# A change to a kernel

A Trainium2 kernel in Tile for eight cores. Each change is traced through the code before it is run; then its result is given, and at the end why.

## The inputs

From the reference program:

~~~python
D_MODEL = 1024
BATCH = 1
SEQ = 1024
DEPTH = 1
N_META = 16
D_MIX = D_MODEL
D_ATTN = D_MIX // 2
D_CONV = D_MIX - D_ATTN
ATTN_HEADS = 4
HEAD_DIM = D_ATTN // (2 * ATTN_HEADS)
V_HEAD_DIM = 2 * HEAD_DIM
ROPE_DIM = HEAD_DIM // 4
ROPE_THETA = 500000.0
CONV_WIDTH = 31
D_FF = 4 * D_MODEL
Q_BLOCK = 128
EPS = 1e-6
N_Q_COLS = ATTN_HEADS * 2 * HEAD_DIM
N_K_COLS = ATTN_HEADS * 2 * HEAD_DIM
N_V_COLS = ATTN_HEADS * V_HEAD_DIM
N_C_COLS = 2 * D_CONV
D_IN = N_Q_COLS + N_K_COLS + N_V_COLS + N_C_COLS
kernel_name = "hymba_diffattn_conformer_hybrid"
_drawn_inputs = setup_float32
def setup_float32(seed: int = 0) -> dict:
    key = jax.random.key(0)
    ks = jax.random.split(key, 20)
    f = jnp.float32
    n = lambda k, shape, s: (jax.random.normal(k, shape, f) * s).astype(f)
    return {
        "x": n(ks[0], (BATCH, SEQ, D_MODEL), 1.0),
        "meta_tokens": n(ks[1], (N_META, D_MODEL), 1.0),
        "norm1_gain": 1.0 + n(ks[2], (DEPTH, D_MODEL), 0.02),
        "w_in": n(ks[3], (DEPTH, D_MODEL, D_IN), D_MODEL ** -0.5),
        "q_norm_gain": 1.0 + n(ks[4], (DEPTH, HEAD_DIM), 0.02),
        "k_norm_gain": 1.0 + n(ks[5], (DEPTH, HEAD_DIM), 0.02),
        "lambda_q1": n(ks[6], (DEPTH, HEAD_DIM), 0.1),
        "lambda_k1": n(ks[7], (DEPTH, HEAD_DIM), 0.1),
        "lambda_q2": n(ks[8], (DEPTH, HEAD_DIM), 0.1),
        "lambda_k2": n(ks[9], (DEPTH, HEAD_DIM), 0.1),
        "subln_gain": 1.0 + n(ks[10], (DEPTH, V_HEAD_DIM), 0.02),
        "conv_w": n(ks[11], (DEPTH, CONV_WIDTH, D_CONV), CONV_WIDTH ** -0.5),
        "conv_b": n(ks[12], (DEPTH, D_CONV), 0.02),
        "conv_ln_gain": 1.0 + n(ks[13], (DEPTH, D_CONV), 0.02),
        "conv_ln_bias": n(ks[14], (DEPTH, D_CONV), 0.02),
        "w_out": n(ks[15], (DEPTH, D_MIX, D_MODEL), D_MIX ** -0.5),
        "norm2_gain": 1.0 + n(ks[16], (DEPTH, D_MODEL), 0.02),
        "w_up": n(ks[17], (DEPTH, D_MODEL, D_FF), D_MODEL ** -0.5),
        "w_down": n(ks[18], (DEPTH, D_FF, D_MODEL), D_FF ** -0.5),
    }
def setup_float32(seed=0):
    import zlib
    import numpy as np
    out = dict(_drawn_inputs(seed))
    spreads = {}
    factors = {'norm1_gain': 2.851,
     'q_norm_gain': 6.126,
     'k_norm_gain': 5.251,
     'lambda_q1': 4.294,
     'lambda_k2': 8.0,
     'subln_gain': 5.054,
     'conv_b': 4.123,
     'conv_ln_gain': 6.486,
     'conv_ln_bias': 7.658,
     'norm2_gain': 3.51}
    for name, (base, spread) in spreads.items():
        noise = np.random.default_rng([zlib.crc32(name.encode()), seed]).standard_normal(out[name].shape)
        drawn = base * np.exp(spread * noise) if base else spread * noise
        out[name] = __import__('jax').numpy.asarray(drawn.astype(out[name].dtype))
    for name, factor in factors.items():
        out[name] = (out[name] * factor).astype(out[name].dtype)
    return out
def setup_inputs():
    return {k: jnp.asarray(v).astype(jnp.bfloat16) for k, v in setup_float32(0).items()}
~~~

## The kernel

This version passes the check below.

~~~python
import contextlib
import numpy as np
from concourse import bass, mybir
from concourse.libnrt import PhysicalAddress, get_dma_mask_from_physical, logical_to_physical_core_id
from concourse.masks import make_identity
AF = mybir.ActivationFunctionType
ALU = mybir.AluOpType
AX = mybir.AxisListType
BF = mybir.dt.bfloat16
F32 = mybir.dt.float32
CORES = ("core_a", "core_b", "hbm")
GROUPS = [list(range(8))]
EPS = 1e-6
NM = 16
LAM_INIT = 0.2
PIECES = ((0, 320), (320, 320), (640, 256), (896, 128))
def input_shard_spec():
    return {
        "x": (None, CORES, None),
        "conv_w": (None, None, CORES),
        "conv_b": (None, CORES),
        "w_up": (None, None, "hbm"),
        "w_down": (None, "hbm", None),
    }
def tables():
    inv = (500000.0 ** (-np.arange(0, 16, 2, dtype=np.float32) / 16.0)).astype(np.float32)
    q = np.arange(128)
    tok = 4 * (q % 32) + q // 32
    pos = np.stack([NM + 128 * t + tok for t in range(8)] + [q], axis=1).astype(np.float32)
    ang = (pos[:, :, None] * inv[None, None, :]).astype(np.float32)
    c, s = np.cos(ang), np.sin(ang)
    rope = np.stack([np.concatenate([c, c], -1), np.concatenate([-s, s], -1)], axis=1).reshape(128, 288)
    mask = np.where(tok[None, :] <= tok[:, None], 0.0, -1e30)
    return rope.astype(np.float32), mask.astype(np.float32)
def kernel(tc, ins, outs):
    nc = tc.nc
    out = outs[0]
    with contextlib.ExitStack() as outer:
        keep = outer.enter_context(tc.sbuf_pool(name="keep", bufs=1))
        work = outer.enter_context(tc.sbuf_pool(name="work", bufs=3))
        wide = outer.enter_context(tc.sbuf_pool(name="wide", bufs=2))
        pb = outer.enter_context(tc.psum_pool(name="pb", bufs=4))
        ptp = outer.enter_context(tc.psum_pool(name="ptp", bufs=2))
        pms = outer.enter_context(tc.psum_pool(name="pms", bufs=1))
        def otile(shape, dt=F32):
            return pms.tile(shape, dt, name="po", tag="po")
        def qtile(shape, dt=F32):
            return pms.tile(shape, dt, name="pq", tag="pq")
        def big(shape, dt=F32):
            return pb.tile(shape, dt, name="big", tag="big")
        xa = [keep.tile([128, 8, 2, 128], BF, name=f"xa{j}") for j in range(4)]
        crecv = keep.tile([128, 8, 64], BF, name="crecv")
        orecv = keep.tile([128, 8, 128], BF, name="orecv")
        h2P = keep.tile([128, 8, 128], BF, name="h2P")
        precv = [keep.tile([128, n], BF, name=f"precv{i}") for i, (_, n) in enumerate(PIECES)]
        alls = [keep.tile([128, 8, n], BF, name=f"all{i}") for i, (_, n) in enumerate(PIECES)]
        shared = [t[:] for t in (*xa, crecv, orecv, h2P, *precv, *alls)]
        cc = outer.enter_context(tc.collective(replica_groups=GROUPS, shared_outs=shared, sems=len(shared)))
        sem = dict(zip(["x0", "x1", "x2", "x3", "c", "o", "h", "p0", "p1", "p2", "p3", "f0", "f1", "f2", "f3"], cc.sems))
        outer.enter_context(tc.manual_schedule())
        nc.scalar.preload_act_table_set("natural_log_exp_and_others")
        xp = keep.tile([128, 1024], BF, name="xp")
        nc.sync.dma_start(out=xp[:], in_=ins["x"][0].rearrange("(j p) d -> p j d", p=4))
        n1 = keep.tile([8, 128], BF, name="n1")
        nc.scalar.dma_start(out=n1[:], in_=ins["norm1_gain"].rearrange("o (c p) -> (o c) p", p=128))
        pid = nc.sync.partition_id()
        w = keep.tile([128, 8, 384], BF, name="w")
        wi = ins["w_in"][0].rearrange("(k p) f -> p k f", p=128)
        head = nc.sync.snap((pid // 2) * 128)
        own = nc.sync.snap(pid * 64)
        for lo, n, src in ((0, 64, own), (64, 64, own + 512), (128, 128, head + 1024), (256, 64, own + 1536), (320, 64, own + 2048)):
            nc.sync.dma_start(out=w[:, :, lo:lo + n], in_=wi[:, :, bass.ds(src, n)])
        rope_np, mask_np = tables()
        tab = keep.tile([128, 2, 9, 16], F32, name="tab")
        nc.sync.dma_start(out=tab[:].rearrange("p a t f -> p (a t f)"), in_=nc.inline_tensor(rope_np, name="rope_table")[:])
        xm = keep.tile([NM, 1024], BF, name="xm")
        nc.scalar.dma_start(out=xm[:], in_=ins["meta_tokens"][:, :])
        ident = keep.tile([128, 128], BF, name="ident")
        make_identity(nc, ident[:])
        cw = keep.tile([32, 64], BF, name="cw")
        nc.gpsimd.dma_start(out=cw[0:31, :], in_=ins["conv_w"][0])
        nc.gpsimd.dma_start(out=cw[31:32, :], in_=ins["conv_b"][:, :])
        anti = keep.tile([32, 32], BF, name="anti")
        nc.gpsimd.memset(anti[:], 0.0)
        nc.gpsimd.affine_select(out=anti[:, 0:31], in_=anti[:, 0:31], compare_op=ALU.not_equal, fill=1.0,
                                base=-30, pattern=[[1, 31]], channel_multiplier=1)
        nc.gpsimd.affine_select(out=anti[:, 31:32], in_=anti[:, 31:32], compare_op=ALU.not_equal, fill=1.0,
                                base=-31, pattern=[[1, 1]], channel_multiplier=1)
        grow = keep.tile([128, 2, 64], BF, name="grow")
        nc.gpsimd.dma_start(out=grow[:, 0, :], in_=ins["q_norm_gain"][:, :].to_broadcast([128, 64]))
        nc.gpsimd.dma_start(out=grow[:, 1, :], in_=ins["k_norm_gain"][:, :].to_broadcast([128, 64]))
        vec = keep.tile([32, 128], BF, name="vec")
        nc.gpsimd.memset(vec[:], 0.0)
        heat = keep.tile([128, 512], BF, name="heat")
        nc.vector.memset(heat[:], 0.0)
        eps = keep.tile([128, 1], F32, name="eps")
        nc.vector.memset(eps[:], EPS)
        hT = keep.tile([128, 2, 8 + 4 + 256], BF, name="hT")
        nc.vector.memset(hT[:, :, 0:8], 0.0)
        W2 = keep.tile([128, 2, 36], BF, name="W2")
        nc.vector.memset(W2[:], 0.0)
        V = keep.tile([128, 9, 128], BF, name="V")
        nc.vector.memset(V[:, 8, :], 0.0)
        identF = keep.tile([128, 128], F32, name="identF")
        nc.vector.tensor_copy(identF[:], ident[:])
        dc = keep.tile([128, 32], BF, name="dc")
        maskp = keep.tile([NM, 4], BF, name="maskp")
        gsel = keep.tile([NM, 4], BF, name="gsel")
        with nc.allow_low_precision("sums of one nonzero 0/1 entry"):
            nc.vector.tensor_reduce(dc[:], ident[:].rearrange("q (p c) -> q c p", p=4), axis=AX.X, op=ALU.add)
            nc.vector.tensor_reduce(maskp[:], ident[0:NM, 0:NM].rearrange("q (j p) -> q p j", p=4), axis=AX.X, op=ALU.add)
            nc.vector.tensor_reduce(gsel[:], ident[0:NM, 0:NM].rearrange("q (j p) -> q j p", p=4), axis=AX.X, op=ALU.add)
        Ps = [keep.tile([128, 1024 + 128], BF, name=f"P{i}") for i in range(3)]
        for P in Ps:
            nc.gpsimd.memset(P[:], 0.0)
        def warm(n, after=None):
            dummy = qtile([128, 512])
            for _ in range(n):
                nc.tensor.matmul(dummy[:], heat[:, 0:128] if after is None else after, heat[:], start=True, stop=True)
        wo = keep.tile([128, 8, 1024], BF, name="wo")
        wu = keep.tile([128, 8, 2048], BF, name="wu")
        wd = keep.tile([128, 16, 1024], BF, name="wd")
        wo_d = ins["w_out"][0].rearrange("(c p) d -> p c d", p=128)
        wu_d = ins["w_up"][0].rearrange("(c p) f -> p c f", p=128)
        wd_d = ins["w_down"][0].rearrange("(c p) d -> p c d", p=128)
        qk = keep.tile([128, 9, 2, 128], BF, name="qk")
        osend = keep.tile([128, 8, 128], BF, name="osend")
        csend = keep.tile([128, 8, 64], BF, name="csend")
        gT = keep.tile([128, 32], F32, name="gT")
        T = keep.tile([128, 2, 36, 32], BF, name="T")
        cb = keep.tile([128, 2], F32, name="cb")
        nlam = keep.tile([128, 1], F32, name="nlam")
        xT = keep.tile([128, 8, 128], BF, name="xT")
        xmT = keep.tile([128, 8, NM], BF, name="xmT")
        junk = qk[:, 0:4].rearrange("q t a b -> q (t a b)")
        ss = keep.tile([128, 4], F32, name="ss")
        nc.scalar.activation(junk[:, 0:512], xp[:, 0:512], AF.Square, accum_out=ss[:, 0:1])
        nc.vector.scalar_tensor_tensor(junk[:, 512:], xp[:, 512:], 1.0, xp[:, 512:], op0=ALU.mult, op1=ALU.mult, accum_out=ss[:, 1:2])
        nc.vector.tensor_add(ss[:, 2:3], ss[:, 0:1], ss[:, 1:2])
        nc.scalar.activation(ss[:, 3:4], ss[:, 2:3], AF.Ln, scale=1.0 / 1024, bias=eps[:])
        rx = keep.tile([128, 1], F32, name="rx")
        nc.scalar.activation(rx[:], ss[:, 3:4], AF.Exp, scale=-0.5)
        warm(6)
        pv = qtile([128, 8], BF)
        nc.tensor.transpose(pv[:], n1[:], ident[0:8, 0:8])
        nc.vector.tensor_copy(gT[:, 0:8], pv[:])
        aT = [keep.tile([128, 16, 128], BF, name=f"aT{i}") for i in range(2)]
        xn = aT[0][:].rearrange("p f q -> p (f q)").bitcast(F32)
        incs = []
        for j in range(4):
            lo = 256 * j
            if j % 2:
                nc.scalar.activation(xn[:, lo:lo + 256], xp[:, lo:lo + 256], AF.Copy, scale=rx[:])
            else:
                nc.vector.tensor_scalar_mul(xn[:, lo:lo + 256], xp[:, lo:lo + 256], rx[:])
        for j in range(4):
            lo = 256 * j
            pxt = ptp.tile([128, 2, 128], F32, name="pt", tag="pt")
            for c in range(2):
                nc.tensor.transpose(pxt[:, c, :], xn[:, lo + 128 * c:lo + 128 * (c + 1)], identF[:])
            nc.scalar.activation(xT[:, 2 * j + 1, :], pxt[:, 1, :], AF.Copy, scale=gT[:, 2 * j + 1:2 * j + 2])
            nc.vector.tensor_scalar_mul(xT[:, 2 * j, :], pxt[:, 0, :], gT[:, 2 * j:2 * j + 1])
            incs.append(cc.remote_dma_broadcast_einops(xa[j][:], xT[:, 2 * j:2 * j + 2, :], remote_sem=sem[f"x{j}"],
                                                       repeat="R p c f -> S p R c f"))
        for j in range(4):
            cc.wait_inc(sem[f"x{j}"], incs[j], acquire=[xa[j][:]])
        nc.gpsimd.tensor_copy(wo[:, 0:1, 0:1], xa[3][:, 0, 0, 0:1].unsqueeze(1))
        warm(2)
        ssm = keep.tile([NM, 3], F32, name="ssm")
        nc.scalar.activation(junk[:NM, :], xm[:], AF.Square, accum_out=ssm[:, 0:1])
        nc.scalar.activation(ssm[:, 1:2], ssm[:, 0:1], AF.Ln, scale=1.0 / 1024, bias=eps[:NM])
        nc.scalar.activation(ssm[:, 2:3], ssm[:, 1:2], AF.Exp, scale=-0.5)
        xmn = aT[1][0:NM].rearrange("p f q -> p (f q)").bitcast(F32)
        nc.scalar.activation(xmn, xm[:], AF.Copy, scale=ssm[:, 2:3])
        cwr = keep.tile([32, 2, 4, 32], BF, name="cwr")
        nc.vector.tensor_copy(cwr[:], cw[:].rearrange("k (g c) -> k g c", g=2).unsqueeze(2).to_broadcast([32, 2, 4, 32]))
        pu = ptp.tile([128, 2, 32], F32, name="pt", tag="pt")
        for g in range(2):
            nc.tensor.matmul(pu[:, g, :], cwr[:, g].rearrange("k p c -> k (p c)"), anti[:], start=True, stop=True)
        for p in range(4):
            nc.vector.tensor_copy(W2[32 * p:32 * p + 32, :, p:p + 31], pu[32 * p:32 * p + 32, :, 0:31])
        nc.vector.tensor_copy(cb[:], pu[:, :, 31])
        for g in range(2):
            nc.vector.tensor_tensor(T[:, g], W2[:, g, :].unsqueeze(2).to_broadcast([128, 36, 32]),
                                    dc[:].unsqueeze(1).to_broadcast([128, 36, 32]), op=ALU.mult)
        nc.vector.tensor_scalar_mul(grow[:, 0, :], grow[:, 0, :], 0.125)
        def proj(t):
            acc = big([128, 512])
            for c in range(8):
                nc.tensor.matmul(acc[:, 0:384], xa[c // 2][:, t, c % 2, :], w[:, c, :], start=c == 0, stop=c == 7)
            return acc
        NF = 3
        acc = {}
        acc[8] = otile([128, 384])
        for t in range(NF):
            acc[t] = big([128, 512])
        def first(cs):
            for c in cs:
                for t in range(NF):
                    nc.tensor.matmul(acc[t][:, 0:384], xa[c // 2][:, t, c % 2, :], w[:, c, :], start=c == 0, stop=c == 7)
        warm(3)
        first(range(0, 2))
        pmt = ptp.tile([128, 8, NM], F32, name="pt", tag="pt")
        for c in range(8):
            nc.tensor.transpose(pmt[:, c, :], xmn[:, 128 * c:128 * (c + 1)], identF[:NM, :NM])
        nc.vector.tensor_tensor(xmT[:], pmt[:], gT[:, 0:8].unsqueeze(2).to_broadcast([128, 8, NM]), op=ALU.mult)
        first(range(2, 4))
        for c in range(8):
            nc.tensor.matmul(acc[8][:NM, 0:384], xmT[:, c, :], w[:, c, :], start=c == 0, stop=c == 7)
        first(range(4, 8))
        acc[NF] = proj(NF)
        for c in range(0, 8, 2):
            nc.sync.dma_start(out=wo[:, c:c + 2, :], in_=wo_d[:, c:c + 2, :])
            if c == 0:
                maskf = keep.tile([128, 128], F32, name="maskf")
                nc.sync.dma_start(out=maskf[:], in_=nc.inline_tensor(mask_np, name="mask_table")[:])
        x = keep.tile([128, 1024], BF, name="x")
        nc.sync.dma_start(out=x[:], in_=ins["x"][0])
        lrow = keep.tile([128, 4, 64], BF, name="lrow")
        for i, nm in enumerate(("lambda_q1", "lambda_q2", "lambda_k1", "lambda_k2")):
            nc.sync.dma_start(out=lrow[:, i, :], in_=ins[nm][:, :].to_broadcast([128, 64]))
        nc.sync.dma_start(out=vec[8:16, :], in_=ins["norm2_gain"].rearrange("o (c p) -> (o c) p", p=128))
        nc.sync.dma_start(out=vec[16:20, :], in_=ins["conv_ln_gain"].rearrange("o (c p) -> (o c) p", p=128))
        nc.sync.dma_start(out=vec[20:24, :], in_=ins["conv_ln_bias"].rearrange("o (c p) -> (o c) p", p=128))
        nc.sync.dma_start(out=vec[24:25, :], in_=ins["subln_gain"][:, :])
        for c in range(8):
            nc.sync.dma_start(out=wu[:, c:c + 1, :], in_=wu_d[:, c:c + 1, :])
        for c in range(0, 8, 2):
            nc.sync.dma_start(out=wd[:, c:c + 2, :], in_=wd_d[:, c:c + 2, :])
        cmask = keep.tile([128, 128], BF, name="cmask")
        nc.gpsimd.tensor_copy(cmask[:], maskf[:])
        st8, state = {}, {}
        def a1(t):
            n = NM if t == 8 else 128
            ac = acc[t]
            sq = work.tile([128, 2, 64], F32, name="sq")
            s2 = work.tile([128, 2], F32, name="s2")
            e = work.tile([128, 64], F32, name="e")
            nc.scalar.activation(sq[:n].rearrange("q a d -> q (a d)"), ac[:n, 0:128], AF.Square)
            nc.scalar.activation(e[:n], ac[:n, 320:384], AF.Exp, scale=-1.0)
            nc.scalar.activation(V[:n, t, :], ac[:n, 128:256], AF.Copy)
            nc.vector.tensor_reduce(s2[:n], sq[:n], axis=AX.X, op=ALU.add)
            nc.vector.tensor_scalar(e[:n], e[:n], 1e18, 1.0, op0=ALU.min, op1=ALU.add)
            st8[t] = (n, s2, e)
        def a2(t):
            n, s2, e = st8[t]
            f = work.tile([128, 2], F32, name="f")
            lnf = work.tile([128, 2], F32, name="lnf")
            sg = work.tile([128, 64], F32, name="sg")
            nc.scalar.activation(lnf[:n], s2[:n], AF.Ln, scale=1.0 / 64, bias=eps[:n])
            nc.scalar.activation(sg[:n], e[:n], AF.Ln)
            nc.scalar.activation(f[:n], lnf[:n], AF.Exp, scale=-0.5)
            nc.scalar.activation(sg[:n], sg[:n], AF.Exp, scale=-1.0)
            st8[t] = (n, f, sg)
        def a3(t):
            n, f, sg = st8[t]
            ac = acc[t]
            y = work.tile([128, 2, 64], F32, name="y")
            for i in range(2):
                nc.vector.scalar_tensor_tensor(y[:n, i, :], ac[:n, 64 * i:64 * i + 64], f[:n, i:i + 1], grow[:n, i, :],
                                               op0=ALU.mult, op1=ALU.mult)
            h = work.tile([128, 64], BF, name="h")
            nc.vector.tensor_mul(h[:n], ac[:n, 256:320], sg[:n])
            if t < 8:
                nc.vector.transpose(hT[:, :, 12 + 32 * t:44 + 32 * t], h[:].rearrange("q (g c) -> q g c", g=2))
            t1 = work.tile([128, 2, 16], F32, name="t1")
            t2 = work.tile([128, 2, 16], F32, name="t2")
            nc.gpsimd.tensor_tensor(t1[:n], y[:n, :, 0:16], tab[:n, 0, t].unsqueeze(1).to_broadcast([n, 2, 16]), op=ALU.mult)
            nc.gpsimd.tensor_tensor(t2[:n, :, 0:8], y[:n, :, 8:16], tab[:n, 1, t, 0:8].unsqueeze(1).to_broadcast([n, 2, 8]), op=ALU.mult)
            nc.gpsimd.tensor_tensor(t2[:n, :, 8:16], y[:n, :, 0:8], tab[:n, 1, t, 8:16].unsqueeze(1).to_broadcast([n, 2, 8]), op=ALU.mult)
            nc.gpsimd.tensor_tensor(y[:n, :, 0:16], t1[:n], t2[:n], op=ALU.add)
            a = work.tile([128, 2, 2, 64], BF, name="a")
            nc.gpsimd.tensor_copy(a[:n, 0], y[:n, 0:1, :].to_broadcast([n, 2, 64]))
            nc.gpsimd.tensor_copy(a[:n, 1, 0, :], y[:n, 1, :])
            nc.gpsimd.tensor_tensor(a[:n, 1, 1, :], y[:n, 1, :], a[:n, 1, 0, :], op=ALU.subtract)
            st8[t] = (a, h)
        def meta_h():
            h = st8[8][1]
            hx = wide.tile([NM, 2, 4, 32], BF, name="hx")
            for g in range(2):
                nc.gpsimd.tensor_tensor(hx[:, g], h[:NM, 32 * g:32 * g + 32].unsqueeze(1).to_broadcast([NM, 4, 32]),
                                        maskp[:].unsqueeze(2).to_broadcast([NM, 4, 32]), op=ALU.mult)
            ph = otile([128, 2, 4])
            for g in range(2):
                nc.tensor.matmul(ph[:, g, :], hx[:, g].rearrange("q p c -> q (p c)"), gsel[:], start=True, stop=True)
            nc.vector.tensor_copy(hT[:, :, 8:12], ph[:])
        def b(t):
            n = NM if t == 8 else 128
            a = st8[t][0]
            pqk = qtile([128, 2, 128], BF)
            for i in range(1 if t == 8 else 0, 2):
                nc.tensor.transpose(pqk[:, i, :n], a[:n, i].rearrange("q b d -> q (b d)"), ident[:n, :n])
            if t == 8:
                nc.vector.tensor_copy(qk[:, 8, 1, :n], pqk[:, 1, :n])
            else:
                nc.vector.tensor_copy(qk[:, t], pqk[:])
        def scores(t):
            n = 128 * (t + 1)
            q = qk[:, t, 0, :]
            chunks = []
            for lo in range(0, n, 512):
                m = min(512, n - lo)
                s = big([128, 512])
                last = lo + m == n
                m0 = m - 128 if last else m
                if last:
                    nc.tensor.matmul(s[:, m0:m], ident[:], cmask[:], start=True, stop=False, skip_group_check=True)
                    nc.tensor.matmul(s[:, m0:m], q, qk[:, t, 1, :], start=False, stop=True, skip_group_check=True)
                if m0:
                    nc.tensor.matmul(s[:, :m0].rearrange("p (a b) -> p a b", b=128), q, qk[:, lo // 128:(lo + m0) // 128, 1, :],
                                     start=True, stop=True, skip_group_check=True)
                chunks.append([s, lo, m, m])
            if chunks[-1][2] == 512:
                s = big([128, 512])
                chunks.append([s, n, 0, 0])
            s, lo, m, _ = chunks[-1]
            nc.tensor.matmul(s[:, m:m + NM], q, qk[:, 8, 1, 0:NM], start=True, stop=True, skip_group_check=True)
            chunks[-1][3] = m + NM
            state[t] = chunks
        def maxes(t):
            chunks = state[t]
            nch = len(chunks)
            mx = work.tile([128, 4], F32, name="mx")
            for i, (s, lo, m, tot) in enumerate(chunks):
                nc.vector.tensor_reduce(mx[:, i:i + 1], s[:, :tot], axis=AX.X, op=ALU.max, negate=True)
            if nch > 1:
                nc.vector.tensor_reduce(mx[:, 3:4], mx[:, 0:nch], axis=AX.X, op=ALU.min)
                nm = mx[:, 3:4]
            else:
                nm = mx[:, 0:1]
            state[t] = (chunks, nm)
        def probs(t):
            chunks, nm = state[t]
            P = Ps[t % 3]
            l = work.tile([128, 4], F32, name="l")
            for i, (s, lo, m, tot) in enumerate(chunks):
                nc.scalar.activation(P[:, lo:lo + tot], s[:, :tot], AF.Exp, bias=nm, accum_out=l[:, i:i + 1])
            state[t] = (P, l, len(chunks))
        def trans(t):
            n = 128 * (t + 1)
            P, l, nch = state[t]
            pt = ptp.tile([128, 8, 128], BF, name="pt", tag="pt")
            for k in range(t + 1):
                nc.tensor.transpose(pt[:, k, :], P[:, 128 * k:128 * k + 128], ident[:])
            po_t = otile([128, 192])
            pmm = po_t[:, 128:192].bitcast(BF)
            nc.tensor.transpose(pmm, P[:, n:n + 128], ident[:])
            state[t] = (pt, po_t, l, nch)
        def evac(t):
            pt, po_t, l, nch = state[t]
            PT = wide.tile([128, 8, 128], BF, name="PT")
            PM = work.tile([128, 128], BF, name="PM")
            half = (t + 1) // 2
            if half:
                nc.scalar.activation(PT[:, 0:half, :], pt[:, 0:half, :], AF.Copy)
            nc.vector.tensor_copy(PM[:], po_t[:, 128:192].bitcast(BF))
            nc.vector.tensor_copy(PT[:, half:t + 1, :], pt[:, half:t + 1, :])
            rl = work.tile([128, 1], F32, name="rl")
            if nch > 1:
                nc.vector.tensor_reduce(l[:, 3:4], l[:, 0:nch], axis=AX.X, op=ALU.add)
                nc.vector.reciprocal(rl[:], l[:, 3:4])
            else:
                nc.vector.reciprocal(rl[:], l[:, 0:1])
            state[t] = (PT, PM, po_t[:, 0:128], rl)
        def pv(t):
            PT, PM, po, rl = state[t]
            for k in range(t + 1):
                nc.tensor.matmul(po, PT[:, k, :], V[:, k, :], start=k == 0, stop=False)
            nc.tensor.matmul(po, PM[:], V[:, 8, :], start=False, stop=True)
        def send(t):
            PT, PM, po, rl = state.pop(t)
            nc.scalar.activation(osend[:, t, :], po, AF.Copy, scale=rl[:])
        a1(8)
        a2(8)
        a3(8)
        for k in range(11):
            if k < 8:
                a1(k)
            if 0 <= k - 3:
                trans(k - 3)
            if 0 <= k - 2 < 8:
                scores(k - 2)
            if 0 <= k - 3:
                evac(k - 3)
            if 0 <= k - 2 < 8:
                maxes(k - 2)
            if k < 8:
                a2(k)
                a3(k)
            if k == 0:
                meta_h()
                b(8)
            if 0 <= k - 2 < 8:
                probs(k - 2)
            if 0 <= k - 3:
                pv(k - 3)
            if k == 8:
                py = big([128, 2, 256])
                for g in range(2):
                    for d in range(9):
                        nc.tensor.matmul(py[:, g, :], T[:, g, 4 * d:4 * d + 4, :].rearrange("q p c -> q (p c)"),
                                         hT[:, g, 12 - d:12 - d + 256], start=d == 0, stop=d == 8)
                Y = keep.tile([128, 8, 2, 32], BF, name="Y")
                for g in range(2):
                    nc.scalar.activation(Y[:, :, g, :], py[:, g, :].rearrange("q (t j) -> q t j", t=8), AF.Identity, bias=cb[:, g:g + 1])
                nc.vector.transpose(csend[:].rearrange("q t c -> q (t c)"), Y[:].rearrange("q t g j -> q (t g j)"))
                cinc = cc.remote_dma_broadcast_einops(crecv[:], csend[:], remote_sem=sem["c"], rearrange="R P S F -> S P R F")
                cc.wait_inc(sem["c"], cinc, acquire=[crecv[:]])
            more = {1: 4, 2: 5, 3: 6, 5: 7}
            if k in more:
                acc[more[k]] = proj(more[k])
            if 0 <= k - 1 < 8:
                b(k - 1)
            if 0 <= k - 3:
                send(k - 3)
        pv2 = qtile([128, 32], BF)
        nc.tensor.transpose(pv2[:], vec[:], ident[:32, :32])
        nc.vector.tensor_copy(gT[:, 8:32], pv2[:, 8:32])
        nc.vector.tensor_scalar_mul(gT[:, 24:25], gT[:, 24:25], 1.0 - LAM_INIT)
        lp = work.tile([128, 2, 64], F32, name="lp")
        nc.vector.tensor_mul(lp[:], lrow[:, 0:2, :], lrow[:, 2:4, :])
        ls = work.tile([128, 2], F32, name="ls")
        nc.vector.tensor_reduce(ls[:], lp[:], axis=AX.X, op=ALU.add)
        le = work.tile([128, 2], F32, name="le")
        nc.scalar.activation(le[:], ls[:], AF.Exp)
        nc.vector.tensor_sub(nlam[:], le[:, 1:2], le[:, 0:1])
        nc.vector.tensor_scalar_add(nlam[:], nlam[:], -LAM_INIT)
        mixT = keep.tile([128, 8, 128], BF, name="mixT")
        hb = keep.tile([128, 1024], BF, name="hb")
        h2T = keep.tile([128, 8, 128], BF, name="h2T")
        r2 = keep.tile([128, 1], F32, name="r2")
        cf = crecv[:].rearrange("p r c -> p (r c)")
        st = work.tile([128, 6], F32, name="st")
        mv = work.tile([128, 2], F32, name="mv")
        rc = work.tile([128, 1], F32, name="rc")
        z = keep.tile([128, 512], BF, name="z")
        nc.vector.bn_stats(st[:], cf)
        nc.vector.bn_aggr(mv[:], st[:])
        nc.scalar.activation(rc[:], mv[:, 1:2], AF.Ln, bias=eps[:])
        nc.scalar.activation(rc[:], rc[:], AF.Exp, scale=-0.5)
        nc.vector.tensor_scalar(z[:], cf, mv[:, 0:1], rc[:], op0=ALU.subtract, op1=ALU.mult)
        pz = qtile([128, 4, 128], BF)
        for c in range(4):
            nc.tensor.transpose(pz[:, c, :], z[:, 128 * c:128 * c + 128], ident[:])
        uz = keep.tile([128, 4, 128], F32, name="uz")
        ez = keep.tile([128, 4, 128], F32, name="ez")
        for c in range(4):
            nc.vector.tensor_scalar(uz[:, c, :], pz[:, c, :], gT[:, 16 + c:17 + c], gT[:, 20 + c:21 + c], op0=ALU.mult, op1=ALU.add)
        nc.scalar.activation(ez[:], uz[:], AF.Exp, scale=-1.0)
        nc.vector.tensor_scalar(ez[:], ez[:], 1e18, 1.0, op0=ALU.min, op1=ALU.add)
        nc.scalar.activation(ez[:], ez[:], AF.Ln)
        nc.scalar.activation(ez[:], ez[:], AF.Exp, scale=-1.0)
        nc.vector.tensor_mul(mixT[:, 4:8, :].rearrange("q c (j p) -> q c p j", p=4), uz[:].rearrange("q c (p j) -> q c p j", p=4),
                             ez[:].rearrange("q c (p j) -> q c p j", p=4))
        oinc = cc.remote_dma_broadcast_einops(orecv[:], osend[:], remote_sem=sem["o"], rearrange="R P S F -> S P R F")
        cc.wait_inc(sem["o"], oinc, acquire=[orecv[:]])
        nc.gpsimd.tensor_copy(wd[:, 8:9, 0:1], orecv[:, 0, 0:1].unsqueeze(1))
        for c in range(8, 16, 2):
            nc.sync.dma_start(out=wd[:, c:c + 2, :], in_=wd_d[:, c:c + 2, :])
        pho = [big([128, 512]) for _ in range(2)]
        for n in range(2):
            nc.tensor.matmul(pho[n][:], ident[:], x[:, 512 * n:512 * n + 512], start=True, stop=False)
        for c in range(4, 8):
            for n in range(2):
                nc.tensor.matmul(pho[n][:], mixT[:, c, :], wo[:, c, 512 * n:512 * n + 512], start=False, stop=False)
        ov = orecv[:].rearrange("p (h c) v -> p h c v", c=2)
        dd = keep.tile([128, 4, 128], F32, name="dd")
        dn = keep.tile([128, 4, 128], BF, name="dn")
        s4 = work.tile([128, 4], F32, name="s4")
        l4 = work.tile([128, 4], F32, name="l4")
        pd = ptp.tile([128, 4, 128], BF, name="pt", tag="pt")
        for hh in range(4):
            nc.vector.scalar_tensor_tensor(dd[:, hh, :], ov[:, hh, 1, :], nlam[:], ov[:, hh, 0, :], op0=ALU.mult, op1=ALU.add)
            nc.scalar.activation(junk[:, 128 * hh:128 * hh + 128], dd[:, hh, :], AF.Square, accum_out=s4[:, hh:hh + 1])
        for i in range(2):
            nc.scalar.activation(l4[:, 2 * i:2 * i + 2], s4[:, 2 * i:2 * i + 2], AF.Ln, scale=1.0 / 128, bias=eps[:])
            nc.scalar.activation(l4[:, 2 * i:2 * i + 2], l4[:, 2 * i:2 * i + 2], AF.Exp, scale=-0.5)
            for hh in range(2 * i, 2 * i + 2):
                nc.vector.tensor_scalar_mul(dn[:, hh, :], dd[:, hh, :], l4[:, hh:hh + 1])
                nc.tensor.transpose(pd[:, hh, :], dn[:, hh, :], ident[:])
        warm(2, dn[:, 3, :])
        for c in range(4):
            src = pd[:, c, :].rearrange("q (p j) -> q p j", p=4)
            dst = mixT[:, c, :].rearrange("q (j p) -> q p j", p=4)
            if c % 2:
                nc.scalar.activation(dst, src, AF.Copy, scale=gT[:, 24:25])
            else:
                nc.vector.tensor_scalar_mul(dst, src, gT[:, 24:25])
        for n in range(2):
            for c in range(4):
                nc.tensor.matmul(pho[n][:], mixT[:, c, :], wo[:, c, 512 * n:512 * n + 512], start=False, stop=c == 3)
        for n in range(2):
            lo = 512 * n
            nc.vector.tensor_copy(hb[:, lo:lo + 256], pho[n][:, 0:256])
            nc.scalar.activation(hb[:, lo + 256:lo + 512], pho[n][:, 256:512], AF.Copy)
        for n in range(4):
            pt8 = ptp.tile([128, 2, 128], BF, name="pt", tag="pt")
            for i in range(2):
                c = 2 * n + i
                nc.tensor.transpose(pt8[:, i, :], hb[:, 128 * c:128 * c + 128], ident[:])
            nc.vector.tensor_scalar_mul(h2T[:, 2 * n, :], pt8[:, 0, :], gT[:, 8 + 2 * n:9 + 2 * n])
            nc.scalar.activation(h2T[:, 2 * n + 1, :], pt8[:, 1, :], AF.Copy, scale=gT[:, 9 + 2 * n:10 + 2 * n])
        def pair_send(dst, src, s):
            for arm in tc.SwitchCoreId([mybir.EngineType.Pool]):
                peer = logical_to_physical_core_id(arm.logical ^ 1, arm.node_id_4)
                pa = PhysicalAddress.from_phys(peer)
                mask = get_dma_mask_from_physical(arm.pa.phys, peer)
                assert mask == 0xFFFF
                cc.remote_dma(dst, src, remote_sem=s, dma_engine_mask=mask, pid=pa.pnc, routing_id=pa.rid)
        pair_send(h2P[:], h2T[:], sem["h"])
        cc.wait_inc(sem["h"], 16, acquire=[h2P[:]])
        sh = work.tile([128, 2], F32, name="sh")
        nc.scalar.activation(junk, hb[:], AF.Square, accum_out=sh[:, 0:1])
        nc.vector.tensor_scalar(sh[:, 1:2], sh[:, 0:1], 1.0 / 1024, EPS, op0=ALU.mult, op1=ALU.add)
        nc.vector.reciprocal(r2[:], sh[:, 1:2])
        part, fin = xp, x
        for who, src in ((0, h2T), (1, h2P)):
            for q in range(4):
                u = big([128, 4, 128])
                for f in range(4):
                    for c in range(8):
                        nc.tensor.matmul(u[:, f, :], wu[:, c, (4 * q + f) * 128:(4 * q + f + 1) * 128], src[:, c, :], start=c == 0, stop=c == 7)
                ru = wide.tile([128, 4, 128], F32, name="ru")
                nc.scalar.activation(ru[:], u[:], AF.Relu)
                nc.vector.tensor_mul(aT[who][:, 4 * q:4 * q + 4, :], ru[:], ru[:])
        def down(who, i):
            lo, n = PIECES[i]
            p = big([128, 512])
            for f in range(16):
                nc.tensor.matmul(p[:, :n], aT[who][:, f, :], wd[:, f, lo:lo + n], start=f == 0, stop=f == 15)
            return p
        def partner(i):
            lo, n = PIECES[i]
            p = down(1, i)
            nc.scalar.activation(part[:, lo:lo + n], p[:, :n], AF.Copy)
            pair_send(precv[i][:], part[:, lo:lo + n], sem[f"p{i}"])
        def recv(i):
            cc.wait_inc(sem[f"p{i}"], 16, acquire=[precv[i][:]])
        finc = {}
        def mine(i):
            lo, n = PIECES[i]
            p = down(0, i)
            tsum = wide.tile([128, 320], F32, name="tsum")
            nc.vector.tensor_tensor(tsum[:, :n], p[:, :n], precv[i][:], op=ALU.add)
            nc.vector.scalar_tensor_tensor(fin[:, lo:lo + n], tsum[:, :n], r2[:], hb[:, lo:lo + n], op0=ALU.mult, op1=ALU.add)
            finc[i] = cc.remote_dma_broadcast_einops(alls[i][:], fin[:, lo:lo + n], remote_sem=sem[f"f{i}"], repeat="R p f -> S p R f")
        def store(i):
            lo, n = PIECES[i]
            cc.wait_inc(sem[f"f{i}"], finc[i], acquire=[alls[i][:]])
            nc.sync.dma_start(out=out[0].rearrange("(r p) d -> p r d", p=128)[:, :, lo:lo + n], in_=alls[i][:])
        partner(0)
        recv(0)
        partner(1)
        recv(1)
        mine(0)
        partner(2)
        store(0)
        recv(2)
        mine(1)
        partner(3)
        store(1)
        recv(3)
        mine(2)
        store(2)
        mine(3)
        store(3)
~~~

## The check

Each version is built for the chip and then run in the instruction-level simulator with its race detector on. The run must end, and the outputs must be finite and agree with the reference within bounds. A version can fail by a data race, a semaphore race, a deadlock, NaN or inf, wrong values, a read of memory that it has not written, or a refusal by the build. The simulator fills memory that was never written with NaN and refuses most reads of bytes that still belong to an earlier tile. Tile gives a tile its slot at its first write; tiles of one tag take their slots in the order in which the code first writes them, while other ready work may be reordered; a deadlock over slots is found when the kernel is built.

## Change 1, to the kernel above

~~~diff
--- before.py
+++ after.py
@@ -280,7 +280,7 @@
             for g in range(2):
                 nc.gpsimd.tensor_tensor(hx[:, g], h[:NM, 32 * g:32 * g + 32].unsqueeze(1).to_broadcast([NM, 4, 32]),
                                         maskp[:].unsqueeze(2).to_broadcast([NM, 4, 32]), op=ALU.mult)
-            ph = otile([128, 2, 4])
+            ph = qtile([128, 2, 4])
             for g in range(2):
                 nc.tensor.matmul(ph[:, g, :], hx[:, g].rearrange("q p c -> q (p c)"), gsel[:], start=True, stop=True)
             nc.vector.tensor_copy(hT[:, :, 8:12], ph[:])
@@ -388,7 +388,6 @@
                 a2(k)
                 a3(k)
             if k == 0:
-                meta_h()
                 b(8)
             if 0 <= k - 2 < 8:
                 probs(k - 2)
@@ -413,6 +412,8 @@
                 b(k - 1)
             if 0 <= k - 3:
                 send(k - 3)
+            if k == 4:
+                meta_h()
         pv2 = qtile([128, 32], BF)
         nc.tensor.transpose(pv2[:], vec[:], ident[:32, :32])
         nc.vector.tensor_copy(gT[:, 8:32], pv2[:, 8:32])
~~~

### Trace

1. The diff, by hunk.
   - Hunk 1: `ph` goes from `otile` (tag `po`, `pms`, bufs=1) to `qtile` (tag `pq`, bufs=1). The shape stays [128, 2, 4] fp32, 32 bytes per partition.
   - Hunk 2: `meta_h()` leaves the `k == 0` block; `b(8)` stays.
   - Hunk 3: `meta_h()` runs at the tail of `k == 4`, after `b(3)` and `send(1)`. Touched: `st8[8]`, tile `h` (work, bufs=3), `hx` (wide, bufs=2), `hT[:, :, 8:12]`, tags `po` and `pq`.

2. Is `st8[8]` still the meta pair at k = 4? `a3(8)` ends with `st8[t] = (a, h)`. Later stages in the loop write only `st8[0]` to `st8[4]` by then. `b(8)` reads element 0 and changes nothing. The name resolves to the same `h`.

3. Does the longer life of `h(8)` starve tag `h`? First writes come in the order h8, h0, h1, h2, h3, h4. h8, h0, h1 fill three slots. The only reader of `h(t)` for t < 8 is `nc.vector.transpose(hT[:, :, 12 + 32 * t:...` in the same `a3`. At k = 2, h0 has had its last read, so its slot is free while h8 keeps its own. h2 then takes h0's slot, h3 h1's, h4 h2's.

4. Step 3 rests on slots being taken from whatever is free. Suppose instead strict rotation: h2 would wait for h8's slot, held until `hx` is computed on GpSimd, behind a3(3)'s GpSimd work that needs `y` written by VectorE after h2. That would be a cycle under written order. The tag `big` tests this assumption: the order is acc0, acc1, acc2, acc3, acc4 (k=1), s0 (k=2), acc5 (k=2), s1 (k=3). Rotation over four would give s1 the slot of acc3, whose last reads sit in `a3(3)`, written after `maxes(1)`, which needs s1 on the same VectorE queue. The given version would therefore lock under strict rotation in written order, yet it passes. With free slots, s1 takes the place of s0, done after `probs(0)`. If work were reordered instead, `hx` depends only on h8 and `maskp` and could run early. The supposed cycle does not form either way.

5. Tag `pq`, one slot. At k = 0: `b(8)`; k = 1: `b(0)`; k = 4: `b(3)`, then `ph`; k = 5: `b(4)`. `b(3)`'s tile ends with `nc.vector.tensor_copy(qk[:, t], pqk[:])`, before `ph`. `ph` ends with `nc.vector.tensor_copy(hT[:, :, 8:12], ph[:])`, before the `b(4)` transposes. The slot holder never waits on a later holder.

6. Tag `po`: previously acc8, ph, po(0). Now acc8, then po(0) from `trans(0)` at k = 3. acc8's last read is in `a3(8)`, before the loop. At k = 4, po(1) is read by `send(1)`, but `ph` no longer needs that bank.

7. Bank and accumulation rules for `ph`. Two matmuls, both `start=True`, fill disjoint columns 0-3 and 4-7 of one bank. The second clears the status bits, not the data, as the Trainium skill's PSUM page states, and nothing accumulates afterwards. K = 16, M = 128: all 128 partitions read by the copy are written. `hx` is built by GpSimd from SBUF operands only, so its lack of PSUM access does not matter.

8. Does `hT[:, :, 8:12]` arrive before its first read? The convolution reads `hT[:, g, 12 - d:12 - d + 256]` at `k == 8`, for d = 0 to 8, touching columns 4 to 267. Columns 0-7 come from the memset, 12-267 from the eight transposes of k = 0 to 7, and 8-11 from `meta_h` at k = 4. No earlier line reads columns 8-11, and Tile orders the k = 8 matmuls behind the copy.

9. Queue neighbours at k = 4: GpSimd runs the a3(4) chain, then the two `hx` multiplies. PE runs `b(3)`, then the `ph` matmuls waiting for `hx`. VectorE copies after them. a3(4) needs nothing from `ph`, so the waits all point backwards. The new `ph` copy is followed by k = 5 work only.

10. `b(8)` does not depend on `meta_h`: it reads `a` and writes `qk[:, 8, 1, :n]`, first used by `scores(0)` at k = 2. Removing the call takes away no needed wait.

11. Weighing: values are the same and arrive four iterations before use. The riskiest access is the late read of `h(8)` through `hx`, closed by the same-iteration transpose that frees the other two `h` slots. A pass is forecast.

Verdict before the run: it passes the check (chance of passing: 90 in 100).

### Result

The version passed the check.

## Why change 1 passed

A near version deadlocked:

~~~text
concourse.bass_interp.DeadlockException: Deadlock detected!
Tile po_860 (needed by I-861, InstMatmult from kernel.py::285) is waiting for a slot of tag 'po' (without tag= or offset=, a tile's tag is its name) of pool 'pms' (bufs=1); all of that tag's slots are held by po_813.
If the tiles on a line above must be live at the same time, raise bufs= for their tag or give some of them another tag.
Core 0, ins I-862, InstMatmult from kernel.py::285 deadlocked waiting for instruction I-861, InstMatmult from kernel.py::285 to start in instruction I-862
[cut]
~~~

From that version to this one:

~~~diff
--- before.py
+++ after.py
@@ -281,5 +281,5 @@
                 nc.gpsimd.tensor_tensor(hx[:, g], h[:NM, 32 * g:32 * g + 32].unsqueeze(1).to_broadcast([NM, 4, 32]),
                                         maskp[:].unsqueeze(2).to_broadcast([NM, 4, 32]), op=ALU.mult)
-            ph = otile([128, 2, 4])
+            ph = qtile([128, 2, 4])
             for g in range(2):
                 nc.tensor.matmul(ph[:, g, :], hx[:, g].rearrange("q p c -> q (p c)"), gsel[:], start=True, stop=True)
@@ -390,6 +390,4 @@
             if k == 0:
                 b(8)
-            if k == 7:
-                meta_h()
             if 0 <= k - 2 < 8:
                 probs(k - 2)
@@ -415,4 +413,6 @@
             if 0 <= k - 3:
                 send(k - 3)
+            if k == 4:
+                meta_h()
         pv2 = qtile([128, 32], BF)
         nc.tensor.transpose(pv2[:], vec[:], ident[:32, :32])
~~~

The easiest place to break is the single-slot accumulator tag. `trans(t)` writes a `po` tile, and that tile lives until `send(t)` at the end of the same trip. A second `po` tile first written between `trans(t)` and `pv(t)` cannot get the slot, and its matmul stands on the tensor queue ahead of `pv(t)`, which the release needs.

The near version does exactly that. `if k == 7: meta_h()` stands after `trans(4)` and `evac(4)` but before `pv(4)` and `send(4)`, and `ph = otile([128, 2, 4])` asks for the same tag. The message fits: `po_860`, needed by I-861 (an `InstMatmult`), waits on `po_813`, which by the written order of the tag is the tile of `trans(4)`. The rule comes from the message, the stated slot order and the written order that `tc.manual_schedule()` keeps on the tensor queue.

Two edits remove it. `ph = qtile([128, 2, 4])` uses tag `pq`, whose last tile, from `b(3)`, ends with `nc.vector.tensor_copy(qk[:, t], pqk[:])`. The call also stands after `send(1)`, so `po` would be free too. By reading, either edit alone breaks the cycle; neither was run alone. The values still arrive at k = 4, before the convolution at `k == 8` reads `hT[:, :, 8:12]`.

On a chip. No chip run of this version is shown, and a pass in the simulator leaves that open.

The trace in hindsight. The forecast was right. Steps 5 and 6 decided it: `pq` is empty between `b(3)` and `b(4)`, and `ph` no longer needs the bank that po(1) uses until `send(1)`. Step 8's columns recount correctly: d = 0 to 8 over a width of 256 touches 4 to 267. Step 4's order for tag `big` also recounts, including s1 needing a slot before `a3(3)` frees acc3.

Step 4's closing remark about early reordering of `hx` rested on a guess, though the free-slot argument before it suffices. The pass settles the open doubt whether the long-lived h8 starves tag `h`. The last step ranked that lifetime above the `po` slot, where the near version broke.

To carry over. When a helper that takes a one-slot PSUM tile moves within a pipelined loop, check whether another tile of that tag is open between its first write and its last read at the new place, and whether the engine work that closes it is queued behind the helper.
